# A change to a kernel

A Trainium2 kernel in raw Bass. Each change is traced through the code before it is run; then its result is given, and at the end why.

## The inputs

From the reference program:

~~~python
D_MODEL = 1024
BATCH = 1
SEQ = 256
DEPTH = 2
GRID_W = 64
CTX_LEN = 256
N_MIXERS = 3
Q_BLOCK = 128
ROPE_THETA = 10000.0
NORM_EPS = 1e-6
N_MOD = 6
MLA_HEADS = 8
MLA_Q_LORA = 512
MLA_KV_LORA = 256
MLA_NOPE = 128
MLA_ROPE = 64
MLA_V = 128
CONV_WIDTH = 3
CONV_DIM = D_MODEL
GQA_HEADS = 16
GQA_KV_HEADS = 8
GQA_HEAD_DIM = 128
MOE_GROUPS = 4
MOE_EXPERTS_PER_GROUP = 8
MOE_EXPERTS = MOE_GROUPS * MOE_EXPERTS_PER_GROUP
MOE_TOP_K = 2
MOE_FF = 512
MOE_BLOCK = 128
HEAD_DIM = 64
ATTN_Q_HEADS = D_MODEL // (2 * HEAD_DIM)
ATTN_KV_HEADS = max(1, ATTN_Q_HEADS // 4)
RET_HEADS = D_MODEL // (2 * HEAD_DIM)
ATTN_WIDTH = ATTN_Q_HEADS * HEAD_DIM
KV_WIDTH = ATTN_KV_HEADS * HEAD_DIM
RET_WIDTH = RET_HEADS * HEAD_DIM
MIX_WIDTH = ATTN_WIDTH + RET_WIDTH
IN_WIDTH = ATTN_WIDTH + 2 * KV_WIDTH + 4 * RET_WIDTH
WINDOW = 128
ATTN_BLOCK = 128
RET_CHUNK = 128
RET_THETA = 10000.0
D_FF = ((8 * D_MODEL // 3 + 127) // 128) * 128
LN_EPS = 1e-5
GN_EPS = 1e-6
def setup_inputs(seed=0):
    out = dict(first_inputs(seed))
    for name, value in second_inputs(seed + 1).items():
        if name != "x":
            out[name + "_2"] = value
    return out
def setup_inputs(seed=0):
    import zlib
    import numpy as np
    out = dict(_drawn_inputs(seed))
    spreads = {}
    factors = {'mla_g_q': 8.0,
     'mla_g_kv': 6.688,
     'moe_b_group': 12.473,
     'attn_sinks_2': 37.618,
     'norm_ffn_g': 3.768,
     'moe_b_expert': 6.032}
    for name, (base, spread) in spreads.items():
        noise = np.random.default_rng([zlib.crc32(name.encode()), seed]).standard_normal(out[name].shape)
        drawn = base * np.exp(spread * noise) if base else spread * noise
        out[name] = __import__('jax').numpy.asarray(drawn.astype(out[name].dtype))
    for name, factor in factors.items():
        out[name] = (out[name] * factor).astype(out[name].dtype)
    return out
~~~

## The kernel

This version passes the check below. Parts that the changes do not touch are left out, as marked.

~~~python
from contextlib import ExitStack
import concourse.bass as bass
import numpy as np
from concourse import mybir
F32 = mybir.dt.float32
F32R = mybir.dt.float32r
I32 = mybir.dt.int32
ACT = mybir.ActivationFunctionType
ALU = mybir.AluOpType
X = mybir.AxisListType.X
P = 128
D = 1024
KD = D // P
TL = 256
TA = 512
# ... lines 16 to 23 left out
EXPERTS = GROUPS * PER_GROUP
# ... lines 25 to 28 left out
LAYERS = 2
D_FF = 2816
FFT = D_FF // P
HD = 64
AH, AKV, RH = 8, 2, 8
ALPHA = (2 * LAYERS) ** 0.25
LN_EPS, GN_EPS = 1e-5, 1e-6
MASKED = -1e30
RING = 6
SLOT = 4096
RING_2 = 4
UNIT = 1024
UNITS = (RING - RING_2) * SLOT // (2 * UNIT)
# ... lines 42 to 47 left out
def shape_constants():
# ... lines 49 to 51 left out
    before = np.triu(np.ones((P, P), f), 1)
# ... lines 53 to 64 left out
    turn = np.zeros((P, P), f)
    for b in range(0, P, 2 * quarter):
        for i in range(quarter):
            turn[b + quarter + i, b + i] = -1.0
            turn[b + i, b + quarter + i] = 1.0
    mla = np.concatenate([cos, sin, turn], axis=1)
# ... lines 71 to 97 left out
VEC = {}
VEC_WIDTH = 0
for _name, _width in (("cond", 2 * KD), ("b_mod", 2 * 48), ("norm_mix", 2 * KD), ("norm_ffn", 2 * KD),
                      ("final", KD), ("g_q", 4), ("g_kv", 2), ("conv", 3 * KD), ("ln", LAYERS * 6 * KD),
                      ("router", 2 * KD * 36), ("router_bias", 2 * 36), ("sinks", LAYERS * AH)):
# ... lines 103 to 109 stand in the diff
    def __init__(self, sem, base=0, per_turn=0):
        self.sem, self.base, self.n, self.per_turn = sem, base, base, per_turn
class Lane:
    def __init__(self, eng, line, spare):
        self.eng, self.line, self.spare, self.turn, self.last = eng, line, spare, None, None
    def wait(self, signal, value):
        value += signal.base
        if self.turn is not None and signal.per_turn:
            value = self.turn * signal.per_turn + value
        self.eng.wait_ge(signal.sem, value)
    def inc(self, ins, signal=None):
        signal = signal or self.line
        ins.then_inc(signal.sem, 1)
        signal.n += 1
        self.last = (signal, signal.n - signal.base)
    def join(self):
        self.wait(*self.last)
    def settle(self):
        self.eng.sem_inc(self.spare.sem, 1)
def program(nc, xT, vec, base_c, mla_c, mix_c, w, out):
    ctx = ExitStack()
    with ctx:
# ... lines 132 to 141 left out
        def shared(name, count, turns=0):
            if name not in reused:
                reused[name] = [ctx.enter_context(nc.semaphore(name)), 0]
            sem, base = reused[name]
            reused[name][1] += count
            return Signal(sem, base, count * turns)
        ring_at = used_bytes[0]
        ring = sb("ring", [P, RING, SLOT])
        XT = sb("XT", [P, KD, TA])
        A_at = used_bytes[0]
        A = sb("A", [P, KD, TA])
        VECS = sb("VECS", [P, VEC_WIDTH])
        BASE = sb("BASE", [P, 4 * P + 13])
        RS = sb("RS", [P, 2, TA])
# ... lines 156 to 160 left out
        ps = ctx.enter_context(nc.psum_tensor("ps", [P, 8, 512], F32))
# ... lines 162 to 180 left out
        mix_in = sig("mix_in")
# ... lines 182 to 186 left out
        loads, frees, arrivals, place_of, before = [], [], [], [], []
# ... lines 188 to 190 left out
        def plan(src, shape, freed_by, at=None):
# ... lines 192 to 206 left out
            signal, value, turn = (*freed_by, 0)[:3]
            frees.append((signal.sem, signal.base + signal.per_turn * turn + value))
# ... lines 209 to 211 left out
        def slot_ready(L, n, later=0):
# ... lines 213 to 224 left out
        def end(L, name):
            if L.last:
                L.join()
            L.eng.sem_inc(stages_done.sem, 1)
            counters[name] += 1
# ... lines 230 to 233 left out
        class Opening:
            SLOTS = 4
            def __init__(self):
                self.cond = sig("mod_cond")
                self.rows = sig("mod_rows")
                self.rows_kept = sig("mod_rows_kept")
                self.turned = sig("mod_turned")
                self.sq_act = shared("norm_sq_act", 4)
                self.sq_dve = shared("norm_sq_dve", 4)
                self.sums = shared("norm_sums", 1)
                self.var = shared("norm_var", 1)
                self.std = shared("norm_std", 1)
                self.scaled = shared("norm_scaled", 8)
                self.gains = sig("open_gains")
                self.done_lat = sig("open_done_lat")
                self.done_ctx = sig("open_done_ctx")
                self.conds = sig("open_conds")
                self.first = len(loads)
                for s in range(self.SLOTS):
                    plan(columns(w["w_mod"][0], 512 * s, 512 * (s + 1)), (KD, 512), (self.rows, s + 1), s)
# ... lines 254 to 279 left out
            def act(self, L):
# ... lines 281 to 292 left out
                L.eng.wait_ge(self.var.sem, 1)
# ... lines 294 to 297 left out
                for k in range(KD):
                    L.eng.wait_ge(self.scaled.sem, k + 1)
# ... lines 300 to 302 left out
            def dve(self, L):
# ... lines 304 to 311 left out
                L.eng.wait_ge(self.sums.sem, 1)
                L.inc(v.tensor_scalar(RS[:, 0, :], ps[:, 6, :], 1.0 / D, NORM_EPS, ALU.mult, ALU.add), self.var)
                L.eng.wait_ge(self.std.sem, 1)
# ... lines 315 to 342 left out
        class LaterMods:
# ... lines 344 to 346 left out
            def __init__(self):
                self.summed = sig("later_summed")
                self.turned = sig("later_turned")
                self.rows = sig("later_rows")
                self.rows_kept = sig("later_rows_kept")
                self.rows_turned = sig("later_rows_turned")
                self.slots = []
# ... lines 354 to 364 left out
            def steps(self, L, first, last):
                for n in range(first, last):
# ... lines 367 to 377 left out
            def turn(self, L, j):
# ... lines 379 to 387 left out
            def keep_rows(self, L, j):
# ... lines 389 to 391 left out
                L.inc(L.eng.copy(STREAM_ROWS, ps[:, 7, :]), self.rows_kept)
            def turn_rows(self, L, j):
                L.eng.wait_ge(self.rows_kept.sem, j + 1)
                for at, rows in self.pieces(self.STREAMED[j], STREAM_ROWS):
                    mm = L.eng.matmul(ps[:, 6, at:at + 2], rows, FOLD[:, :], start=True, stop=True)
                L.inc(mm, self.rows_turned)
# ... lines 398 to 403 stand in the diff
        def stream_high(L, made, k, signals):
            L.wait(made, k + 1)
            L.inc(L.eng.copy(XS[:, 0, k, :], XT[:, k, 0:TL]), signals[0])
        def stream_low(L, k, signals):
            L.wait(signals[0], k + 1)
            L.inc(L.eng.tensor_tensor(XS[:, 1, k, :], XT[:, k, 0:TL], high(XS[:, 0, k, :]), ALU.subtract), signals[1])
        class Norm:
            def __init__(self, name, l, which, tokens):
                self.l, self.which, self.T = l, which, tokens
                plain = which == 2
                self.split = stream_split(0, 0)
                self.sq_act = shared("norm_sq_act", KD // 2)
                self.sq_dve = shared("norm_sq_dve", KD // 2)
                self.sums = shared("norm_sums", 1)
                self.var = shared("norm_var", 1)
                self.std = shared("norm_std", 1)
                self.scaled = shared("norm_scaled", KD)
                self.done = shared("norm_done", 0 if plain else KD * tokens // TL)
            def pe(self, L):
                begin(L, "pe")
                for k in range(KD):
                    L.wait(self.sq_dve if k % 2 else self.sq_act, k // 2 + 1)
                    mm = L.eng.matmul(ps[:, 6, 0:self.T], ONES, A[:, k, 0:self.T], start=k == 0, stop=k == KD - 1)
                L.inc(mm, self.sums)
                end(L, "pe")
            def act(self, L):
# ... lines 430 to 433 left out
                for k in range(0, KD, 2):
                    L.inc(L.eng.activation(A[:, k, 0:T], XT[:, k, 0:T], ACT.Square), self.sq_act)
                if self is norms[2]:
                    for i in range(CONV_AHEAD):
                        conv.round_weights(L, i)
                if self is norms[4]:
                    for u in range(2):
                        ffns[0].round_weights(L, u)
                L.wait(self.var, 1)
# ... lines 443 to 446 left out
                if self.which < 2:
                    gain, mod = GAIN[self.l], MOD[self.l]
                    for k in range(KD):
                        L.wait(self.scaled, k + 1)
                        for c in range(T // TL):
                            a = A[:, k, c * TL:(c + 1) * TL]
                            L.inc(L.eng.activation(a, a, ACT.Identity, bias=mod[:, 3 * KD * self.which + k, c:c + 1],
                                                   scale=gain[:, self.which, k, c:c + 1]), self.done)
# ... lines 455 to 462 left out
            def dve(self, L):
# ... lines 464 to 467 left out
                for k in range(1, KD, 2):
                    L.inc(L.eng.tensor_tensor(A[:, k, 0:T], XT[:, k, 0:T], XT[:, k, 0:T], ALU.mult), self.sq_dve)
                if self is norms[2]:
                    for i in range(CONV_AHEAD):
                        conv.split_weights(L, i)
                L.wait(self.sums, 1)
                L.inc(L.eng.tensor_scalar(RS[:, 0, 0:T], ps[:, 6, 0:T], 1.0 / D, NORM_EPS, ALU.mult, ALU.add), self.var)
                if self is norms[4]:
                    for u in range(2):
                        ffns[0].split_weights(L, u)
                L.wait(self.std, 1)
                L.inc(L.eng.reciprocal(RS[:, 0, 0:T], RS[:, 0, 0:T]))
                L.join()
                for k in range(KD):
                    if self.which < 2:
                        L.inc(L.eng.tensor_tensor(A[:, k, 0:T], XT[:, k, 0:T], RS[:, 0, 0:T], ALU.mult), self.scaled)
                        if self is norms[2] and k >= 2:
                            conv.split_stream(L, k - 2)
                    else:
                        L.inc(L.eng.scalar_tensor_tensor(out=XT[:, k, 0:T], in0=XT[:, k, 0:T],
                                                         scalar=vcol("final", KD)[:, k:k + 1], in1=RS[:, 0, 0:T],
                                                         op0=ALU.mult, op1=ALU.mult), self.scaled)
                        if k >= 2:
                            stream_low(L, k - 2, self.split)
# ... lines 492 to 494 left out
                if self.which == 2:
                    for k in (KD - 2, KD - 1):
                        stream_low(L, k, self.split)
                    for u in range(2, UNITS):
                        ffns[0].split_weights(L, u)
                end(L, "dve")
# ... lines 501 to 507 stand in the diff
                self.squares = shared("norm_sq_act", KD, 3)
                self.sums = shared("norm_sums", 1, 3)
                self.var = shared("norm_var", 1, 3)
                self.std = shared("norm_std", 1, 3)
                self.scaled = shared("norm_scaled", KD, 3)
                self.done = shared("norm_done", KD, 3)
            def mean_tile(self, L, added, k, value=None):
                if k == 0:
                    L.eng.wait_ge(mix_in.sem, 16)
                L.wait(added, value or k + 1)
                mm = L.eng.matmul(ps[:, self.banks[0], 0:TL], MEAN, XT[:, k, 0:TL], start=k == 0, stop=k == KD - 1)
                if k == KD - 1:
                    L.inc(mm, self.mean)
            def pe(self, L):
                for k in range(KD):
                    L.wait(self.squares, k + 1)
                    mm = L.eng.matmul(ps[:, self.banks[1], 0:TL], MEAN, LN_TILES[:, k, TL:TA], start=k == 0, stop=k == KD - 1)
                L.inc(mm, self.sums)
                end(L, "pe")
            def act(self, L):
                for k in range(KD):
                    L.wait(self.centred, k + 1)
                    L.inc(L.eng.activation(LN_TILES[:, k, TL:TA], LN_TILES[:, k, 0:TL], ACT.Square), self.squares)
                L.wait(self.var, 1)
                L.inc(L.eng.activation(RS[:, 0, 0:TL], RS[:, 0, 0:TL], ACT.Sqrt), self.std)
                for k in range(KD):
                    L.wait(self.scaled, k + 1)
                    L.inc(L.eng.activation(XT[:, k, 0:TL], XT[:, k, 0:TL], ACT.Identity,
                                           bias=LNP[:, (2 * self.i + 1) * KD + k:(2 * self.i + 1) * KD + k + 1]), self.done)
                    if k:
                        stream_high(L, self.done, k - 1, self.split)
                stream_high(L, self.done, KD - 1, self.split)
                end(L, "act")
            def dve(self, L):
                L.wait(self.mean, 1)
                for k in range(KD):
                    L.inc(L.eng.tensor_tensor(LN_TILES[:, k, 0:TL], XT[:, k, 0:TL], ps[:, self.banks[0], 0:TL], ALU.subtract), self.centred)
                if self.next:
                    stage, later = self.next
                    stage.split_weights(L, UNITS - 1, later)
                L.wait(self.sums, 1)
                L.inc(L.eng.tensor_scalar(RS[:, 0, 0:TL], ps[:, self.banks[1], 0:TL], LN_EPS / ALPHA ** 2, None, ALU.add), self.var)
                L.wait(self.std, 1)
# ... lines 551 to 584 left out
        class Mla:
            PAIRS, UNITS_Q = 4, 8
            def __init__(self, later):
# ... lines 588 to 626 left out
            def pe(self, L):
                pe, later = L.eng, self.later
                pe.wait_ge(mla_in.sem, 16)
                def squares_sum(first, count, bank, width):
                    for c in range(count):
                        L.eng.wait_ge(self.squares.sem, first + c + 1)
# ... lines 633 to 680 left out
                for t in range(4):
# ... lines 682 to 688 left out
                    if t == 1:
                        L.eng.wait_ge(self.var.sem, 2)
# ... lines 691 to 792 left out
                for m in range(KD):
                    if m == 7:
                        L.eng.wait_ge(self.y_added.sem, 1)
# ... lines 796 to 803 left out
            def act(self, L):
                begin(L, "act")
                act = L.eng
                for i in range(7):
# ... lines 808 to 815 left out
                    if i == 4:
                        L.eng.wait_ge(self.var.sem, 1)
# ... lines 818 to 820 left out
                for i in range(16):
                    if i == 8:
                        L.eng.wait_ge(self.var.sem, 2)
# ... lines 824 to 875 left out
            def dve(self, L):
# ... lines 877 to 884 left out
                def normalise_latents(i):
                    width = Q_LORA if i else KV_LORA
                    rs = RS[:, i, 0:TL if i else TA]
                    L.eng.wait_ge(self.sums.sem, i + 1)
                    L.inc(dve.tensor_scalar(rs, ps[:, 5 + i, 0:TL if i else TA], 1.0 / width, NORM_EPS, ALU.mult, ALU.add), self.var)
                    L.eng.wait_ge(self.std.sem, i + 1)
# ... lines 891 to 941 left out
                done = 58
# ... lines 943 to 962 left out
                for m in range(KD):
# ... lines 964 to 967 left out
                    last = min(done + 3, total)
                    later.steps(L, done, last)
                    done = last
# ... lines 971 to 977 left out
        def gated_tile(L, l, which, tokens, ready, value, bank, m):
            L.wait(ready, value)
# ... lines 980 to 984 left out
        class Moe:
            def __init__(self, l, tokens, norm):
                self.l, self.T, self.NT, self.norm = l, tokens, tokens // P, norm
                self.NB = blocks_of(tokens)
                NT = self.NT
# ... lines 990 to 1026 left out
                for e in range(EXPERTS):
                    done = (self.down, 0) if e < EXPERTS - 1 else (self.pairs_in[1], 16 * (NT // 2))
# ... lines 1029 to 1031 left out
                NT, NB = self.NT, self.NB
# ... lines 1033 to 1080 left out
            def pe(self, L):
                pe, NT, NB = L.eng, self.NT, self.NB
                router = vcol("router", KD * 36, self.l * KD * 36).rearrange("p (k n) -> p k n", k=KD)
                for k in range(KD):
                    L.wait(self.norm.done, (k + 1) * self.T // TL)
# ... lines 1086 to 1171 left out
            def act(self, L):
# ... lines 1173 to 1191 left out
                def keep_tokens():
                    act.copy(self.XB.rearrange("p c a -> p (c a)"), ps[:, 3, :]).then_inc(self.x_kept.sem, 1)
                act.wait_ge(self.block_turned.sem, 1)
                keep_tokens()
                with act.Fori(0, EXPERTS // 2) as pair:
                    for a in range(2):
                        lo, hi = self.range_of(act, pair, a)
                        with act.Fori(lo, hi) as b:
# ... lines 1200 to 1206 left out
                            act.copy(self.YS, ps[:, 7, :]).then_inc(self.y_kept.sem, 1)
# ... lines 1208 to 1215 left out
            def dve(self, L):
# ... lines 1217 to 1232 left out
                def softmax(values, out_ap, n, turn):
                    step(v.tensor_reduce(self.M1[:, :, 0], values, X, ALU.max))
                    step(v.tensor_tensor(out_ap, values, lanes(self.M1, n), ALU.subtract), self.less_max)
                    L.wait(self.exps, turn)
# ... lines 1237 to 1243 left out
                bias = vcol("router_bias", 36, 36 * self.l)
# ... lines 1245 to 1386 left out
        class Conv:
            def __init__(self):
                self.tiles = sig("conv_tiles")
                self.kept = sig("conv_kept")
                self.gate_in = sig("conv_gate_in")
                self.w_high = shared("split_high", 4 * KD)
                self.w_split = shared("split_ready", 4 * KD)
                self.x_high = sig("conv_x_high")
                self.x_split = sig("conv_x_split")
                win = w["conv_w_in"][0]
                pieces = [columns(win, part * D + half * 512, part * D + half * 512 + 512)
                          for half in range(2) for part in (1, 2, 0)]
                pieces += [columns(w["conv_w_out"][0], 512 * i, 512 * (i + 1)) for i in range(2)]
                self.slots = [plan(piece, (KD, 512), (self.w_split, 4 * i + 4)) for i, piece in enumerate(pieces)]
                self.y_first = 3 * KD
# ... lines 1402 to 1405 left out
            def round_stream(self, L, k):
                L.wait(norms[2].done, k + 1)
# ... lines 1408 to 1411 left out
            def round_weights(self, L, i):
                if i % 4 == 0:
                    slot_ready(L, self.slots[i // 4])
                if i >= UNITS:
                    L.eng.wait_ge(self.tiles.sem, i - UNITS + 1)
                L.inc(L.eng.copy(self.parts(i)[0], self.unit(i)), self.w_high)
            def split_weights(self, L, i):
                L.wait(self.w_high, i + 1)
                high_part, low_part = self.parts(i)
                L.inc(L.eng.tensor_tensor(low_part, self.unit(i), high(high_part), ALU.subtract), self.w_split)
            def pe(self, L):
                pe = L.eng
                for i in range(4 * KD):
                    L.wait(self.w_split, i + 1)
                    if 8 <= i < self.y_first + 8:
# ... lines 1427 to 1429 left out
                        else:
                            L.eng.wait_ge(self.kept.sem, 4 * (2 * (part // 3) + part % 3 - 1) + t + 1)
# ... lines 1432 to 1444 left out
            def act(self, L):
                act = L.eng
                begin(L, "act")
                for i in range(CONV_AHEAD, UNITS):
                    self.round_weights(L, i)
                for i in range(4 * KD):
                    part, t = i // 4, i % 4
                    if i < self.y_first and part % 3 == 0:
                        if part:
                            L.eng.wait_ge(self.kept.sem, t + 1)
                        L.eng.wait_ge(self.tiles.sem, i + 1)
                        L.inc(act.copy(CG[:, t, :], ps[:, i % 8, 0:TL]), self.gate_in)
                    if i + UNITS < 4 * KD:
                        self.round_weights(L, i + UNITS)
                    if i < self.y_first and part % 3 == 2:
                        m = 4 * (part // 3) + t
                        L.eng.wait_ge(self.kept.sem, 8 * (part // 3) + 4 + t + 1)
                        L.inc(act.copy(CONV_BS[:, 0, m, :], BZ[:, m, :]), self.x_high)
                end(L, "act")
            def dve(self, L):
# ... lines 1465 to 1474 left out
                for i in range(4 * KD):
# ... lines 1476 to 1486 left out
                    if i + UNITS < 4 * KD:
                        self.split_weights(L, i + UNITS)
                    if kind == 1:
                        L.join()
                        L.inc(v.tensor_scalar(CZ[:, t, :], CU[:, t, 0:TL], taps[:, 0, m:m + 1], None, ALU.mult))
                        for j in (1, 2):
                            L.join()
                            L.inc(v.scalar_tensor_tensor(out=CZ[:, t, :], in0=CU[:, t, j:j + TL], scalar=taps[:, j, m:m + 1],
                                                         in1=CZ[:, t, :], op0=ALU.mult, op1=ALU.add))
                        L.join()
# ... lines 1497 to 1500 left out
                end(L, "dve")
# ... lines 1502 to 1504 left out
        LN_TILES = arena[:, 0:KD * TA].rearrange("p (k t) -> p k t", k=KD)
# ... lines 1506 to 1513 left out
        RETAINED = [SC, PT]
# ... lines 1515 to 1517 left out
        ys_at = arena_at + 4 * arena_used()
        take(KD * 2 * TL)
        HS = place("HS", [P, 2, FFT, TL], F32R, heads_at)
        YS = place("YS", [P, KD, 2, TL], F32R, ys_at)
# ... lines 1522 to 1527 stand in the diff
        COS_A, SIN_A, COS_R, SIN_R = (MIXC[:, i * TL:(i + 1) * TL] for i in range(4))
        TURN_A, TURN_R, HEAD_MEAN = (MIXC[:, 4 * TL + i * P:4 * TL + (i + 1) * P] for i in range(3))
# ... lines 1530 to 1535 stand in the diff
            def __init__(self, ln, use, gu, dn):
                self.ln, self.gu, self.dn = ln, gu, dn
                self.w_high = shared("split_high", FFN_UNITS)
                self.w_split = shared("split_ready", FFN_UNITS)
                self.w_used = shared("split_used", FFN_UNITS)
                for signal in (self.w_high, self.w_split, self.w_used):
                    signal.per_turn = SPLITS_PER_LAYER
                self.x_split = stream_split(2 * use, 1)[1]
                self.low_kept = shared("ffn_low_kept", 2 * FFT, 2)
                self.summed = shared("ffn_summed", FFT, 2)
                self.silu = shared("ffn_silu", FFT, 2)
                self.y_low_kept = shared("ffn_y_low_kept", KD - 1, 2)
                self.hidden = shared("ffn_hidden", FFT, 2)
                self.h_high = shared("ffn_h_high", FFT, 2)
                self.h_split = shared("ffn_h_split", FFT, 2)
                self.y_added = shared("ffn_y_added", KD, 2)
# ... lines 1552 to 1574 left out
            def units_used(self, L, count):
                L.wait(self.w_used, count + UNITS)
            def round_weights(self, L, u, later=0):
                n, source, _ = self.unit(u)
                slot_ready(L, n, later)
                self.units_used(L, u + 1 - UNITS + later * SPLITS_PER_LAYER)
                L.inc(L.eng.copy(self.parts(u)[0], source), self.w_high)
            def split_weights(self, L, u, later=0):
                wh, wl = self.parts(u)
                L.wait(self.w_high, u + 1 + later * SPLITS_PER_LAYER)
                L.inc(L.eng.tensor_tensor(wl, self.unit(u)[1], high(wh), ALU.subtract), self.w_split)
            def pe(self, L):
# ... lines 1587 to 1606 left out
                        L.wait(self.hidden, f - 1)
                    for a in range(2):
                        products(2 * f + a, 2 * (f % 2) + a, XS)
                for m in range(KD):
                    if m >= 2:
# ... lines 1612 to 1620 stand in the diff
                def round_weights(u):
                    if u < FFN_UNITS:
                        self.round_weights(L, u)
                def round_hidden(f):
                    L.wait(self.hidden, f + 1)
                    L.inc(act.copy(HS[:, 0, f, :], HF[f % 2]), self.h_high)
                def keep_low(u, o, bank, signal):
                    self.units_used(L, u + 1)
                    L.inc(act.copy(o, ps[:, bank, TL:2 * TL]), signal)
                for f in range(FFT):
                    round_weights(UNITS + 2 * f)
                    if f >= 2:
                        L.wait(self.hidden, f - 1)
                    keep_low(2 * f, SA[f % 2], 2 * (f % 2), self.low_kept)
                    if f:
                        round_hidden(f - 1)
                    round_weights(UNITS + 2 * f + 1)
                    L.wait(self.summed, f + 1)
                    L.inc(act.activation(SA[f % 2], SA[f % 2], ACT.Silu), self.silu)
                    if f >= 2:
                        L.wait(self.h_split, f - 1)
# ... lines 1642 to 1656 stand in the diff
                def split_weights(u):
                    if u < FFN_UNITS:
                        self.split_weights(L, u)
                def sum_parts(i, o, bank, signal=None):
                    L.wait(self.low_kept, i + 1)
                    L.inc(v.tensor_tensor(o, o, ps[:, bank, 0:TL], ALU.add), signal)
                def split_hidden(f):
                    L.wait(self.h_high, f + 1)
                    L.inc(v.tensor_tensor(HS[:, 1, f, :], HF[f % 2], high(HS[:, 0, f, :]), ALU.subtract), self.h_split)
                for f in range(FFT):
                    split_weights(UNITS + 2 * f)
# ... lines 1668 to 1670 left out
                    split_weights(UNITS + 2 * f + 1)
                    sum_parts(2 * f + 1, HF[f % 2], 2 * (f % 2) + 1)
                    L.wait(self.silu, f + 1)
                    L.join()
                    L.inc(v.tensor_tensor(HF[f % 2], SA[f % 2], HF[f % 2], ALU.mult), self.hidden)
                split_hidden(FFT - 1)
                stage, later = self.next
# ... lines 1678 to 1683 stand in the diff
                        L.inc(v.tensor_tensor(SA[m % 2], SA[m % 2], y, ALU.add))
# ... lines 1685 to 1694 stand in the diff
        VALUE_UNIT, GATE_UNIT, Y_UNIT, B_UNIT = 12, 16, 20, 24
        class Mixer:
            ROTATED = ([("ka", 0)] + [("qa", t) for t in range(4)] + [("qr", t) for t in range(4)] + [("kr", t) for t in range(4)])
            VALUE_STEP, GATE_STEP, STEPS = 13, 17, 21
            PAIRS = 4
            def __init__(self, ln):
                self.ln = ln
# ... lines 1702 to 1706 left out
                self.x_high, self.x_split = stream_split(1, 1)
# ... lines 1708 to 1727 left out
                self.centred = sig("mix_centred", 4)
                self.squares = shared("norm_squares", 4, 1)
                self.vars = shared("norm_vars", 4, 1)
                self.var = sig("mix_var", 4)
# ... lines 1732 to 1761 left out
            def units_used(self, L, count):
                L.wait(self.w_used, count + UNITS)
            def round_weights(self, L, u, later=0):
                n, source = self.unit(u)
                slot_ready(L, n, later)
                self.units_used(L, u + 1 - UNITS + later * SPLITS_PER_LAYER)
                L.inc(L.eng.copy(self.parts(u)[0], source), self.w_high)
            def split_weights(self, L, u, later=0):
                high_part, low_part = self.parts(u)
                L.wait(self.w_high, u + 1 + later * SPLITS_PER_LAYER)
                L.inc(L.eng.tensor_tensor(low_part, self.unit(u)[1], high(high_part), ALU.subtract), self.w_split)
# ... lines 1773 to 1788 left out
            def pe(self, L):
# ... lines 1790 to 1812 left out
                def turn(i):
# ... lines 1814 to 1909 left out
                def r_finish(m):
# ... lines 1911 to 1916 left out
                    kept = RETAINED[m % 2]
# ... lines 1918 to 1925 left out
                def mean(m):
# ... lines 1927 to 1929 left out
                    else:
                        L.wait(self.centred, m)
                    L.inc(pe.matmul(ps[:, 3, 0:TL], HEAD_MEAN, O4[:, m, :], start=True, stop=True), self.means)
                def variance(m):
                    L.wait(self.squares, m + 1)
                    L.wait(self.decayed, 4)
                    if m >= 2:
                        L.wait(self.var, m - 1)
# ... lines 1938 to 1995 left out
            def act(self, L):
                act = L.eng
                begin(L, "act")
                def keep_raw(i):
# ... lines 2000 to 2006 left out
                    scale = HD ** -0.5 if part in ("qa", "kr") else 1.0
# ... lines 2008 to 2054 left out
                def square(m):
                    L.wait(self.centred, m + 1)
                    L.inc(act.activation(O2[:, m, :], O4[:, m, :], ACT.Square), self.squares)
                def root(m):
                    L.wait(self.var, m + 1)
# ... lines 2060 to 2088 left out
            def dve(self, L):
                v = L.eng
                begin(L, "dve")
                v.wait_ge(mix_in.sem, 16)
# ... lines 2093 to 2150 left out
                def decay(m):
# ... lines 2152 to 2156 left out
                    kept = RETAINED[m % 2]
                    L.inc(v.tensor_tensor(kept[:, :, 0:TL], ps[:, 0:2, 0:TL], DECAY[:, 2 * m:2 * m + 2, :], ALU.mult))
                    L.inc(v.tensor_tensor(kept[:, :, TL:3 * P], ps[:, 0:2, TL:3 * P], DECAY[:, 2 * m:2 * m + 2, 0:P], ALU.mult), self.decayed)
                def centre(m):
                    L.wait(self.means, m + 1)
                    L.inc(v.tensor_tensor(O4[:, m, :], O4[:, m, :], ps[:, 3, 0:TL], ALU.subtract), self.centred)
                def gate(m):
                    if m == 0:
                        L.wait(self.gated, 1)
                    L.wait(self.squares, m + 1)
# ... lines 2167 to 2170 left out
                def scale(m):
                    L.wait(self.std, m + 1)
# ... lines 2173 to 2188 left out
                self.split_weights(L, B_UNIT + 2)
                centre(2)
                gate(1)
                scale(0)
                add_eps(1)
                centre(3)
                gate(2)
                scale(1)
                self.split_weights(L, B_UNIT + 3)
# ... lines 2198 to 2200 left out
                scale(2)
                split_gated(1)
                add_eps(3)
                scale(3)
                split_gated(2)
                split_gated(3)
                for i in range(4):
                    self.units_used(L, B_UNIT + i + 1)
                    xs = XT[:, 2 * i:2 * i + 2, 0:TL]
                    L.inc(v.scalar_tensor_tensor(out=xs, in0=ps[:, 4 + i, :].rearrange("p (m t) -> p m t", m=2), scalar=1.0 / ALPHA,
                                                 in1=xs, op0=ALU.mult, op1=ALU.add), self.y_added)
                    if i in (1, 2):
                        ffns[1].split_weights(L, i - 1)
                for u in range(2, UNITS - 1):
                    ffns[1].split_weights(L, u)
                end(L, "dve")
        opening = Opening()
        norms = [None, Norm("norm1", 0, 1, TL), Norm("norm2", 1, 0, TL), Norm("norm3", 1, 1, TL), Norm("norm4", 1, 2, TL)]
        later = LaterMods()
        mla = Mla(later)
        moes = [None, None]
        moes[0] = Moe(0, TL, norms[1])
        conv = Conv()
# ... lines 2224 to 2230 stand in the diff
        ffns[0].next = lns[0].next = (mixer, 0)
        lns[1].next = (ffns[1], 0)
        ffns[1].next = lns[2].next = (ffns[0], 1)
        for l in range(LAYERS):
            before_layer = [s.n for s in slot_in]
# ... lines 2236 to 2240 left out
        assert (len(loads) - layer_first) % (RING_2 * LAYERS) == 0
        gu = w["ffn1_w_gu_2"][0].rearrange("(k p) (a n) -> p k a n", p=P, a=2)
        plan(gu[:, :, :, 0:2 * P], (KD, 2, 2 * P), (ffns[0].w_split, 4, LAYERS))
        first_stack = [opening, mla, norms[1], moes[0], norms[2], conv, norms[3], moes[1], norms[4]]
        layer = [ffns[0], lns[0], mixer, lns[1], ffns[1], lns[2]]
# ... lines 2246 to 2248 left out
        def _(sp):
            sp.dma_start(VECS[:, :], vec).then_inc(const_in.sem, 16)
            sp.dma_start(BASE[:, :], base_c).then_inc(const_in.sem, 16)
            sp.dma_start(XT[:, :, :], xT).then_inc(x_in.sem, 16)
# ... lines 2253 to 2259 left out
            while n < len(loads):
                moe = next((m for m in moes if m.first == n - RING), None)
# ... lines 2262 to 2268 left out
                with sp.Fori(0, EXPERTS // 2 - 1) as pair:
# ... lines 2270 to 2284 left out
            sp.wait_ge(stages_done.sem, 3 * (len(first_stack) + 1 + LAYERS * len(layer)))
            sp.dma_start(out, XT[:, :, 0:TL]).then_inc(const_in.sem, 16)
            sp.wait_ge(const_in.sem, 48)
        @block.gpsimd
        def _(pool):
# ... lines 2290 to 2295 stand in the diff
            act.wait_ge(const_in.sem, 32)
            end(L, "act")
            for s in first_stack:
                s.act(L)
            L.eng.wait_ge(stages_done.sem, 3 * counters["act"])
            act.dma_start(MIXC, mix_c).then_inc(mix_in.sem, 16)
            L.line, L.last = loop_line["act"], None
            with act.Fori(0, LAYERS) as l:
                L.turn = l
# ... lines 2305 to 2308 left out
        def _(pe):
            L = Lane(pe, line["pe"], spare)
            pe.sem_inc(ffns[0].w_used.sem, UNITS)
            end(L, "pe")
            for s in first_stack:
                s.pe(L)
            with pe.Fori(0, LAYERS) as l:
                L.turn = l
# ... lines 2317 to 2319 left out
        def _(dve):
# ... lines 2321 to 2323 left out
            end(L, "dve")
            for s in first_stack:
                s.dve(L)
            L.line, L.last = loop_line["dve"], None
            with dve.Fori(0, LAYERS) as l:
                L.turn = l
                dve.wait_ge(stages_done.sem, l * (3 * PER_LAYER_STAGES) + 3 * counters["dve"])
                L.settle()
                L.inc(dve.tensor_copy(LNP[:, 0:6 * KD], VECS[:, bass.ds(l * (6 * KD) + VEC["ln"], 6 * KD)]))
# ... lines 2333 to 2341 left out
def lay_out(inputs):
# ... lines 2343 to 2352 left out
    ln = np.stack([a[f"ln{i}_{s}_2"] for i in (1, 2, 3) for s in "gb"], axis=1)
# ... lines 2354 to 2381 left out
~~~

## The check

Each version is built for the chip and then run in the instruction-level simulator with its race detector on. The run must end, and the outputs must be finite and agree with the reference within bounds. A version can fail by a data race, a semaphore race, a deadlock, NaN or inf, wrong values, a read of memory that it has not written, or a refusal by the build. The simulator fills memory that was never written with NaN and refuses most reads of bytes that still belong to an earlier tile.

## Change 1, to the kernel above

~~~diff
--- before.py
+++ after.py
@@ -103,7 +103,7 @@
     VEC[_name] = VEC_WIDTH
     VEC_WIDTH += _width
 ACT_PER_LAYER = 0
-DVE_PER_LAYER = 133
+DVE_PER_LAYER = 149
 SPLITS_PER_LAYER = 2 * FFN_UNITS + MIXER_UNITS
 assert SPLITS_PER_LAYER % UNITS == 0
 class Signal:
@@ -398,6 +398,103 @@
             def pieces(self, i, rows):
                 l, s = self.SLOTS[i]
                 return [(TL + 2 * (4 * s + t - 16 if l == 0 else 32 + 4 * s + t), rows[:, t * P:(t + 1) * P]) for t in range(4)]
+        class EarlyLayerNorm:
+            FIRST = 4
+            def __init__(self, i):
+                self.i = i
+                self.split = stream_split(i + 1, 1)
+                self.centre = shared("ln_centre", 1, 2)
+                self.ready = shared("ln_sums_ready", 3, 2)
+                self.kept = shared("ln_kept", 3, 2)
+                self.less_mean = shared("ln_less_mean", KD, 2)
+                self.mean = shared("ln_mean", 1, 3)
+                self.centred = shared("ln_centred", KD, 3)
+                self.squares = shared("norm_sq_act", KD, 3)
+                self.sums = shared("norm_sums", 1, 3)
+                self.var = shared("norm_var", 1, 3)
+                self.std = shared("norm_std", 1, 3)
+                self.scaled = shared("norm_scaled", KD, 3)
+                self.done = shared("norm_done", KD, 3)
+            def pe_centre(self, L):
+                L.eng.wait_ge(mix_in.sem, 16)
+                L.wait(self.ready, 1)
+                L.inc(L.eng.matmul(ps[:, 6, 0:TL], MEAN, LN_SUM, start=True, stop=True), self.centre)
+            def pe(self, L):
+                last = KD - 1
+                L.wait(self.ready, 2)
+                L.eng.matmul(ps[:, 6, 0:TL], MEAN, LN_SUM, start=True, stop=False)
+                L.wait(self.ready, 3)
+                L.eng.matmul(ps[:, 7, 0:TL], MEAN, LN_SQUARES, start=True, stop=False)
+                L.wait(self.centred, KD)
+                L.inc(L.eng.matmul(ps[:, 6, 0:TL], MEAN, LN_OFF[:, last, :], start=False, stop=True), self.mean)
+                L.wait(self.squares, KD)
+                L.inc(L.eng.matmul(ps[:, 7, 0:TL], MEAN, LN_SQ[:, last, :], start=False, stop=True), self.sums)
+                end(L, "pe")
+            def act_centre(self, L):
+                L.wait(self.centre, 1)
+                L.inc(L.eng.activation(LN_CENTRE, ps[:, 6, 0:TL], ACT.Copy, scale=float(KD // self.FIRST)), self.kept)
+            def act_square(self, L, k):
+                L.wait(self.centred, k + 1)
+                L.inc(L.eng.activation(LN_SQ[:, k, :], LN_OFF[:, k, :], ACT.Square), self.squares)
+            def act(self, L):
+                self.act_square(L, KD - 1)
+                L.wait(self.mean, 1)
+                L.inc(L.eng.activation(LN_MEAN_SQ, ps[:, 6, 0:TL], ACT.Square), self.kept)
+                L.inc(L.eng.copy(LN_MEAN, ps[:, 6, 0:TL]), self.kept)
+                L.wait(self.var, 1)
+                L.inc(L.eng.activation(RS[:, 0, 0:TL], RS[:, 0, 0:TL], ACT.Sqrt), self.std)
+                stage, later = self.next
+                stage.round_weights(L, UNITS - 1, later)
+                for k in range(KD):
+                    L.wait(self.scaled, k + 1)
+                    L.inc(L.eng.activation(XT[:, k, 0:TL], XT[:, k, 0:TL], ACT.Identity,
+                                           bias=LNP[:, (2 * self.i + 1) * KD + k:(2 * self.i + 1) * KD + k + 1]), self.done)
+                    if k:
+                        stream_high(L, self.done, k - 1, self.split)
+                stream_high(L, self.done, KD - 1, self.split)
+                end(L, "act")
+            def dve_first(self, L, k):
+                if k:
+                    L.join()
+                    other = XT[:, 0, 0:TL] if k == 1 else LN_SUM
+                    L.inc(L.eng.tensor_tensor(LN_SUM, other, XT[:, k, 0:TL], ALU.add), self.ready if k == self.FIRST - 1 else None)
+            def dve_centre(self, L, k):
+                L.wait(self.kept, 1)
+                L.inc(L.eng.tensor_tensor(LN_OFF[:, k, :], XT[:, k, 0:TL], LN_CENTRE, ALU.subtract), self.centred)
+            def dve_sum(self, L, k):
+                L.join()
+                other = LN_OFF[:, self.FIRST, :] if k == self.FIRST + 1 else LN_SUM
+                L.inc(L.eng.tensor_tensor(LN_SUM, other, LN_OFF[:, k, :], ALU.add), self.ready if k == KD - 2 else None)
+            def dve_sum_square(self, L, k):
+                L.wait(self.squares, k + 1)
+                L.join()
+                other = LN_SQ[:, 0, :] if k == 1 else LN_SQUARES
+                L.inc(L.eng.tensor_tensor(LN_SQUARES, other, LN_SQ[:, k, :], ALU.add), self.ready if k == KD - 2 else None)
+            def dve(self, L):
+                L.wait(self.kept, 2)
+                L.wait(self.sums, 1)
+                L.inc(L.eng.scalar_tensor_tensor(out=RS[:, 0, 0:TL], in0=ps[:, 7, 0:TL], scalar=LN_EPS / ALPHA ** 2, in1=LN_MEAN_SQ,
+                                                 op0=ALU.add, op1=ALU.subtract), self.var)
+                L.wait(self.std, 1)
+                L.inc(L.eng.reciprocal(RS[:, 0, 0:TL], RS[:, 0, 0:TL]))
+                L.join()
+                for k in range(KD):
+                    L.wait(self.less_mean, k + 1)
+                    L.inc(L.eng.scalar_tensor_tensor(out=XT[:, k, 0:TL], in0=LN_OFF[:, k, :],
+                                                     scalar=LNP[:, 2 * self.i * KD + k:2 * self.i * KD + k + 1],
+                                                     in1=RS[:, 0, 0:TL], op0=ALU.mult, op1=ALU.mult), self.scaled)
+                    if k >= 2:
+                        stream_low(L, k - 2, self.split)
+                for k in (KD - 2, KD - 1):
+                    stream_low(L, k, self.split)
+                stage, later = self.next
+                stage.split_weights(L, UNITS - 1, later)
+                end(L, "dve")
+            def pool(self, L):
+                L.wait(self.kept, 3)
+                for k in range(KD):
+                    d = LN_OFF[:, k, :]
+                    L.inc(L.eng.tensor_tensor(d, d, LN_MEAN, ALU.subtract), self.less_mean)
         x_high, x_split = sig("x_high"), sig("x_split")
         def stream_split(use, per_turn):
             return [Signal(s.sem, KD * use, 3 * KD * per_turn) for s in (x_high, x_split)]
@@ -501,7 +598,7 @@
         class LayerNorm:
             def __init__(self, i):
                 self.i = i
-                self.banks = (2, 3) if i == 1 else (6, 7)
+                self.banks = (2, 3)
                 self.split = stream_split(i + 1, 1)
                 self.mean = shared("ln_mean", 1, 3)
                 self.centred = shared("ln_centred", KD, 3)
@@ -1522,6 +1619,8 @@
         XS = place("XS", [P, 2, KD, TL], F32R, A_at)
         WS = place("WS", [P, 2, UNITS, UNIT], F32R, ring_at + 4 * RING_2 * SLOT)
         after_hidden = 2 * FFT * TL
+        LN_OFF, LN_SQ = (A[:, i * KD // 2:(i + 1) * KD // 2, :].rearrange("p k t -> p (k t)").rearrange("p (k t) -> p k t", k=KD)
+                         for i in range(2))
         SA, HF = ([arena[:, after_hidden + (2 * j + i) * TL:after_hidden + (2 * j + i + 1) * TL] for i in range(2)] for j in range(2))
         MIXC = take(4 * TL + 3 * P + 3 * P + P + RH * TL)
         Y, O4, O2 = (A[:, 2 * i:2 * i + 2, :].rearrange("p k t -> p (k t)").rearrange("p (m t) -> p m t", m=4) for i in range(3))
@@ -1530,6 +1629,8 @@
         MASK = MIXC[:, 4 * TL + 3 * P:4 * TL + 6 * P]
         MEAN = MIXC[:, 4 * TL + 6 * P:4 * TL + 7 * P]
         DECAY = MIXC[:, 4 * TL + 7 * P:].rearrange("p (h t) -> p h t", h=RH)
+        LN_SUM, LN_SQUARES = HF
+        LN_CENTRE, LN_MEAN, LN_MEAN_SQ = RS[:, 1, 0:TL], RS[:, 1, TL:TA], RS[:, 0, TL:TA]
         LNP = sb("LNP", [P, 6 * KD + 2 * AH])
         SINK, SINK_LESS = LNP[:, 6 * KD:6 * KD + AH], LNP[:, 6 * KD + AH:]
         class Ffn:
@@ -1612,9 +1713,8 @@
                         L.wait(self.y_added, m - 1)
                     for third in range(3):
                         products(2 * FFT + 3 * m + third, 4 + m % 2, HS)
-                    if m >= 1:
-                        self.ln.mean_tile(L, self.y_added, m - 1)
-                self.ln.mean_tile(L, self.y_added, KD - 1)
+                    if m == self.ln.FIRST:
+                        self.ln.pe_centre(L)
                 end(L, "pe")
             def act(self, L):
                 act = L.eng
@@ -1642,15 +1742,22 @@
                     keep_low(2 * f + 1, HF[f % 2], 2 * (f % 2) + 1, self.low_kept)
                 round_hidden(FFT - 1)
                 for m in range(KD):
+                    if m == self.ln.FIRST + 1:
+                        self.ln.act_centre(L)
                     for third in range(3):
                         round_weights(2 * FFT + UNITS + 3 * m + third)
+                    if m == KD - 2:
+                        for k in range(KD - 2):
+                            self.ln.act_square(L, k)
                     if m >= 2 and m < KD - 1:
                         L.wait(self.y_added, m - 1)
                     if m < KD - 1:
                         keep_low(2 * FFT + 3 * m + 2, SA[m % 2], 4 + m % 2, self.y_low_kept)
                 stage, later = self.next
-                for u in range(UNITS):
+                for u in range(UNITS - 1):
                     stage.round_weights(L, u, later)
+                    if u == 0:
+                        self.ln.act_square(L, KD - 2)
                 end(L, "act")
             def dve(self, L):
                 v = L.eng
@@ -1678,6 +1785,16 @@
                 for m in range(KD):
                     for third in range(3):
                         split_weights(2 * FFT + UNITS + 3 * m + third)
+                    if m == KD - 3:
+                        L.join()
+                        for k in range(m):
+                            self.ln.dve_centre(L, k)
+                    if m == KD - 2:
+                        L.join()
+                        self.ln.dve_centre(L, m - 1)
+                        self.ln.dve_sum(L, m - 1)
+                        for k in range(1, m):
+                            self.ln.dve_sum_square(L, k)
                     y, xs = ps[:, 4 + m % 2, 0:TL], XT[:, m, 0:TL]
                     if m < KD - 1:
                         L.wait(self.y_low_kept, m + 1)
@@ -1685,10 +1802,18 @@
                         L.join()
                         y = SA[m % 2]
                     else:
-                        for u in range(2):
-                            stage.split_weights(L, u, later)
+                        stage.split_weights(L, 0, later)
+                        self.ln.dve_sum_square(L, m - 1)
+                        stage.split_weights(L, 1, later)
                         self.units_used(L, 2 * FFT + 3 * m + 3)
                     L.inc(v.scalar_tensor_tensor(out=xs, in0=y, scalar=0.5 / ALPHA, in1=xs, op0=ALU.mult, op1=ALU.add), self.y_added)
+                    if m < self.ln.FIRST:
+                        self.ln.dve_first(L, m)
+                    if m >= KD - 2:
+                        L.join()
+                        self.ln.dve_centre(L, m)
+                    if m == KD - 2:
+                        self.ln.dve_sum(L, m)
                 for u in range(2, UNITS - 1):
                     stage.split_weights(L, u, later)
                 end(L, "dve")
@@ -2224,7 +2349,7 @@
         moes[1] = Moe(1, TL, norms[3])
         layer_first = len(loads)
         second_stack.append(layer_first)
-        lns = [LayerNorm(i) for i in range(3)]
+        lns = [EarlyLayerNorm(0), LayerNorm(1), EarlyLayerNorm(2)]
         ffns = [Ffn(lns[0], 0, "ffn1_w_gu_2", "ffn1_w_down_2")]
         mixer = Mixer(lns[1])
         ffns.append(Ffn(lns[2], 1, "ffn2_w_gu_2", "ffn2_w_down_2"))
@@ -2290,6 +2415,10 @@
             L = Lane(pool, line["pool"], spare)
             for m in moes:
                 m.pool(L)
+            with pool.Fori(0, LAYERS) as l:
+                L.turn = l
+                for i in (0, 2):
+                    lns[i].pool(L)
         @block.scalar
         def _(act):
             L = Lane(act, line["act"], spare)
~~~

### Trace

1. The diff in order, without judgement.
- `DVE_PER_LAYER` goes from 133 to 149.
- New class `EarlyLayerNorm` adds semaphores `ln_centre`, `ln_sums_ready`, `ln_kept` and `ln_less_mean`. It uses banks 6 and 7, `LN_OFF`/`LN_SQ`, `RS` and `XT`.
- `LayerNorm.banks` is fixed at (2, 3).
- `LN_OFF`/`LN_SQ` are halves of `A`. `LN_SUM`/`LN_SQUARES` are `HF[0]`/`HF[1]`. `LN_CENTRE`, `LN_MEAN` and `LN_MEAN_SQ` are quarters of `RS`.
- `Ffn.pe` drops `mean_tile` and calls `pe_centre` at m=4. `Ffn.act` adds the centre and squares and rounds only `UNITS - 1` units ahead. `Ffn.dve` adds sums and centring.
- `lns` has the early form at 0 and 2. The Pool queue gets a loop over layers.

2. Does the line count agree with 149? `dve_first` uses the line at k=1,2 (k=3 goes to `ready`): 2. `dve_sum` uses it at k=5: 1. `dve_sum_square` uses it at k=1..5: 5. The reciprocal was counted before as well. That is 8 extra per early norm, 16 for two, and 133+16=149. Every new Activation `inc` names a signal, so `ACT_PER_LAYER = 0` holds.

3. Semaphore budgets. `ready`: 1 at `dve_first(3)`, 2 at `dve_sum(6)`, 3 at `dve_sum_square(6)`. `kept`: centre, squared mean, mean. `less_mean`: 8. With two users, turn 1 for `lns[2]` waits `kept` at 6+3+value. Mean, centred, squares, sums, var, std, scaled and done keep three users, at bases in construction order. Each new semaphore has one incrementing engine, and no wait is ambiguous.

4. Is the arithmetic right? `act_centre` scales the mean of four tiles by 8/4=2, so c is the mean of tiles 0..3. The offsets of those tiles sum to zero per token, so summing only tiles 4,5,6 in `LN_SUM` and tile 7 on PE gives the full mean. Squares take k=0..6 in `LN_SQUARES` and k=7 on PE, all eight. `(ps + eps) - LN_MEAN_SQ` is the variance plus eps; Pool removes the mean before scaling. Subtracting c first limits cancellation.

5. Can the down loop deadlock? `UNITS` is 2*4096/2048=4, and `FFN_UNITS` is 44+24=68. First trip: m=0 rounds units 48,49,50, and DVE splits them.
- Act m=5 waits `centre` 1. PE issues it after m=4 products (units 56..58, split by DVE m=3) and needs `ready` 1 from DVE m=3, whose `y_low_kept` 4 is from Act m=3. No cycle.
- DVE m=5 splits 63..65 after Act's centre; Act's last rounding waits for 62 used units, which PE m=5 gives with `y_added` 4. `dve_centre(0..4)` then finds `kept` 1.
- DVE m=6 splits 66,67, does centre(5), then waits squares 2..6. Act m=6 rounds 66,67 and squares 0..5 before its `keep_low`, with centred 6 supplied beforehand.
- DVE m=7 waits for next unit 0, then squares 7; Act does `round_weights(0)` then `act_square(6)`, centred 7 being from m=6. Next units 1 and 2 need PE units 65 and 66, whose splits exist. Unit 3 is now rounded in `act` of the norm, and DVE splits it at the end.
The waits all go forward.

6. Is `A` still in use as `XS`? `LN_OFF[k]` covers elements 256k, exactly `XS[:,0,k]`; `LN_SQ[k]` covers `XS[:,1,k]`. Down products on PE follow all `XS` products, and DVE at m=5 has passed `y_low_kept` from them. Later `stream_high(k)` overwrites `LN_OFF[k]` only after `done` k+1, after `scaled` k+1, the last read. `stream_low` overwrites `LN_SQ` after `sums`. These aliases close.

7. Pool writes `LN_OFF` after `kept` 3. Act reached that after `mean` (PE's read of tile 7, DVE's sums through `ready` 2) and after its own square of tile 7. The Trainium skill calls ScalarE strict FIFO. DVE reads tile k after `less_mean` k+1. Each Pool instruction touches its own tile, with no cross-partition read, and Pool has no PSUM operand.

8. `HF` reuse. `LN_SUM` is first written at m=1; HF[0] was last read for f=20, before DVE's `split_hidden(21)` wait on `h_high`. `LN_SQUARES` is first written at m=6, after f=21 was rounded and split. PE reads `LN_SUM` for the centre before `kept` 1, which precedes the overwrite by `dve_sum(5)`. `RS` quarters: `LN_MEAN` is read by Pool, then DVE `scaled`, then Act, so the next turn's write is ordered.

9. Banks 6 and 7: the down products use 4 and 5. Bank 6 is reopened after `ready` 2, past Act's centre read. The open groups lie in different banks, so `start` in one does not clear the other; the Trainium skill's PSUM page gives the zero region as one bank. Act reads 6 after `mean`, DVE reads 7 after `sums`. The removed PE wait on the last `y_added` is replaced by `centred` 8, which follows it on DVE.

10. Same-engine reads on DVE: is each join real? `last` after a split for `(ffns[0], 1)` carries 69, without `SPLITS_PER_LAYER`, so that join is weak. At m=7 in `ffns[1]`, `dve_sum_square(6)` relies on it. Its operand `LN_SQUARES` was written at m=6, before the later line join after the `SA` add; `LN_SQ[6]` has the squares wait. Safe.

11. The same weak join now precedes `end` in `lns[2].dve`. What could be unfinished? Only `stream_low` writes and a weight split. PE waits `x_split` and `w_split` for those; the output DMA reads `XT`, whose DVE writes Act consumed through `scaled` before `done`. The DVE write to `LNP` at the next turn is ordered after its own earlier reads by `stream_low`, whose wait for Act's `stream_high` comes after `scaled`, and Act's `end` joins its `stream_high`, after the bias reads. No conflicting access is left.

12. Operands: `HF`, `A` and `MEAN` are F32 views; the scaled Copy from PSUM to SBUF is a normal activation. `mix_in` is waited in `pe_centre` before `MEAN`. Nothing large is allocated.

13. Weighing: no fault found. The riskiest access is Act's `stream_high` over `LN_OFF`, shared by DVE, Pool and Act, closed by `L.wait(self.scaled, k + 1)`. The weak joins at the layer end are the remaining doubt. The forecast is a pass.

Verdict before the run: it passes the check (chance of passing: 82 in 100).

### Result

The version passed the check. It also gave the right result on a Trainium2 chip.

## Why change 1 passed

A near version failed with a data race:

~~~text
RaceCondition: Single-core race (core 0)
READ(XT_50) without proper synchronization with prior op WRITE(XT_50) which is DVE instruction #917, but this READ is only synchronized with DVE instructions through #916.
[cut]
~~~

From that version to this one:

~~~diff
--- before.py
+++ after.py
@@ -1787,7 +1787,9 @@
                         split_weights(2 * FFT + UNITS + 3 * m + third)
                     if m == KD - 3:
+                        L.join()
                         for k in range(m):
                             self.ln.dve_centre(L, k)
                     if m == KD - 2:
+                        L.join()
                         self.ln.dve_centre(L, m - 1)
                         self.ln.dve_sum(L, m - 1)
~~~

The place most easily broken is a DVE instruction reading `XT` soon after another DVE instruction wrote it. At m=4 DVE adds into `SA`, joins, then writes `XT[:, 4, ...]` with `self.y_added`. At m=5 it splits units 63, 64 and 65, and `dve_centre(L, 4)` reads that tile.

The wait inside `dve_centre`, `L.wait(self.kept, 1)`, reaches back only to `ready` 1, issued at m=3. The used-unit waits behind the splits reach no `y_added` count past 4, also m=3. The added `L.join()` waits on the `w_split` count of unit 65, issued after the write, so it covers it. At m=6 the second join does the same for tile 5 before `dve_centre(L, m - 1)`.

The near version lacks exactly these two joins. Its message has a read of `XT` synchronised through #916 but not #917. Likely #916 is the `SA` add joined at m=4, #917 the `XT` write, and the read `dve_centre(L, 4)`; the message does not name the read.

The rule, from the message and the Trainium skill's VectorE page: queue order does not make a same-engine read-after-write safe. That page also says one intervening DVE op removed the stale read, so harm on a chip is unlikely; the near version was not run there.

The trace in hindsight. No single step decides it: step 5 orders the `kept` wait and step 10 asks "is each join real?", but neither tests the two joins before `dve_centre`, where the near version broke. Step 10 looks only at `dve_sum_square(6)`.

Step 5 is false in "units 56..58, split by DVE m=3": m=3 splits 57, 58 and 59, and unit 56 is split at m=2. The order it argues still holds.

The other counts recompute: 133+16=149, `kept` at 6+3+value, and 69 for the weak join. The pass on simulator and chip agrees with the deadlock, aliasing and weak-join closures of steps 5, 6, 10 and 11; on the chip it shows a right result, not a proof of each order.

To carry over. When a change makes an engine read tiles that the same engine wrote in an earlier loop trip, find for the newest tile a wait whose count is reached only after that write, or an explicit drain between the write and the read, and check that waits on other engines' signals do not stop one trip short.
